# A change to a kernel

A Trainium2 kernel in Tile for eight cores. Each change is traced through the code before it is run; then its result is given, and at the end why.

## The reference

~~~python
import jax, jax.numpy as jnp
from jax import lax
import numpy as np
D_MODEL = 2048
BATCH = 1
SEQ = 256
DEPTH = 2
GRID_W = 64
MLA_HEADS = 8
Q_LORA = 512
KV_LORA = 512
QK_NOPE = 128
QK_ROPE = 64
V_HEAD = 128
ROPE_THETA = 10000.0
Q_BLOCK = 128
NA_HEADS = 8
NA_HEAD_DIM = 128
NA_KH = 8
NA_KW = 16
D_FF = 4 * D_MODEL
EPS = 1e-6
MLA_W = MLA_HEADS * V_HEAD
NA_W = NA_HEADS * NA_HEAD_DIM
IN_WIDTHS = (Q_LORA, KV_LORA, QK_ROPE, NA_W, NA_W, NA_W, D_MODEL, D_MODEL)
IN_SPLITS = tuple(int(v) for v in np.cumsum(IN_WIDTHS)[:-1])
IN_TOTAL = int(sum(IN_WIDTHS))
kernel_name = "hybrid_mla_natten_sqrelu_encoder"
def rmsnorm(x, g):
    xf = x.astype(jnp.float32)
    y = xf * lax.rsqrt(jnp.mean(xf * xf, axis=-1, keepdims=True) + EPS)
    return (y * g.astype(jnp.float32)).astype(x.dtype)
def rope(x, cos, sin):
    x1, x2 = jnp.split(x, 2, axis=-1)
    return jnp.concatenate([x1 * cos - x2 * sin, x2 * cos + x1 * sin], axis=-1)
def mla_attention(q_nope, q_pe, k_nope, k_pe, v):
    B, S, H, _ = q_nope.shape
    nblk = S // Q_BLOCK
    scale = (QK_NOPE + QK_ROPE) ** -0.5
    qn_b = q_nope.reshape(B, nblk, Q_BLOCK, H, QK_NOPE).transpose(1, 0, 2, 3, 4)
    qp_b = q_pe.reshape(B, nblk, Q_BLOCK, H, QK_ROPE).transpose(1, 0, 2, 3, 4)
    def block(args):
        qn, qp = args
        s = (jnp.einsum('bqhd,bkhd->bhqk', qn, k_nope)
             + jnp.einsum('bqhd,bkd->bhqk', qp, k_pe)).astype(jnp.float32) * scale
        p = jax.nn.softmax(s, axis=-1).astype(v.dtype)
        return jnp.einsum('bhqk,bkhd->bqhd', p, v)
    out = lax.map(block, (qn_b, qp_b))
    return out.transpose(1, 0, 2, 3, 4).reshape(B, S, H * V_HEAD)
def neighbourhood_attention(q, k, v, rpb):
    B, S, H, d = q.shape
    rows = S // GRID_W
    kh = min(NA_KH, rows)
    r = jnp.arange(rows)
    row_start = jnp.clip(r - kh // 2, 0, rows - kh)
    row_idx = row_start[:, None] + jnp.arange(kh)[None, :]
    c = jnp.arange(GRID_W)
    col_start = jnp.clip(c - NA_KW // 2, 0, GRID_W - NA_KW)
    col_ok = (c[None, :] >= col_start[:, None]) & (c[None, :] < col_start[:, None] + NA_KW)
    qg = q.reshape(B, rows, GRID_W, H, d)
    kg = k.reshape(B, rows, GRID_W, H, d)[:, row_idx]
    vg = v.reshape(B, rows, GRID_W, H, d)[:, row_idx]
    s = jnp.einsum('brqhd,brikhd->brhqik', qg, kg).astype(jnp.float32) * (d ** -0.5)
    dy = row_idx - r[:, None] + (NA_KH - 1)
    dx = jnp.clip(c[None, :] - c[:, None], -(NA_KW - 1), NA_KW - 1) + (NA_KW - 1)
    bias = rpb.astype(jnp.float32)[:, dy][..., dx]
    bias = bias.transpose(1, 0, 3, 2, 4)
    s = jnp.where(col_ok[:, None, :], s + bias[None], -jnp.inf)
    p = jax.nn.softmax(s.reshape(B, rows, H, GRID_W, kh * GRID_W), axis=-1)
    p = p.reshape(B, rows, H, GRID_W, kh, GRID_W).astype(v.dtype)
    out = jnp.einsum('brhqik,brikhd->brqhd', p, vg)
    return out.reshape(B, S, H * d)
def setup_float32(seed: int = 0) -> dict:
    key = jax.random.key(0)
    ks = jax.random.split(key, 16)
    f32 = jnp.float32
    def w(k, shape, fan_in):
        return jax.random.normal(k, shape, f32) * fan_in ** -0.5
    def gain(k, shape):
        return 1.0 + 0.01 * jax.random.normal(k, shape, f32)
    return {
        "x": jax.random.normal(ks[0], (BATCH, SEQ, D_MODEL), f32),
        "norm_mix": gain(ks[1], (DEPTH, D_MODEL)),
        "w_in": w(ks[2], (DEPTH, D_MODEL, IN_TOTAL), D_MODEL),
        "norm_qa": gain(ks[3], (DEPTH, Q_LORA)),
        "w_uq": w(ks[4], (DEPTH, Q_LORA, MLA_HEADS * (QK_NOPE + QK_ROPE)), Q_LORA),
        "norm_kva": gain(ks[5], (DEPTH, KV_LORA)),
        "w_ukv": w(ks[6], (DEPTH, KV_LORA, MLA_HEADS * (QK_NOPE + V_HEAD)), KV_LORA),
        "rpb": 0.02 * jax.random.normal(ks[7], (DEPTH, NA_HEADS, 2 * NA_KH - 1, 2 * NA_KW - 1), f32),
        "w_o_mla": w(ks[8], (DEPTH, MLA_W, D_MODEL), MLA_W),
        "w_o_na": w(ks[9], (DEPTH, NA_W, D_MODEL), NA_W),
        "w_out": w(ks[10], (DEPTH, D_MODEL, D_MODEL), D_MODEL),
        "norm_mlp": gain(ks[11], (DEPTH, D_MODEL)),
        "w_ff1": w(ks[12], (DEPTH, D_MODEL, D_FF), D_MODEL),
        "w_ff2": w(ks[13], (DEPTH, D_FF, D_MODEL), D_FF),
        "norm_final": gain(ks[14], (D_MODEL,)),
    }
def reference_float32(x, norm_mix, w_in, norm_qa, w_uq, norm_kva, w_ukv, rpb, w_o_mla, w_o_na,
              w_out, norm_mlp, w_ff1, w_ff2, norm_final):
    B, S, _ = x.shape
    pos = jnp.arange(S, dtype=jnp.float32)
    inv_freq = 1.0 / (ROPE_THETA ** (jnp.arange(0, QK_ROPE, 2, dtype=jnp.float32) / QK_ROPE))
    ang = pos[:, None] * inv_freq[None, :]
    cos = jnp.cos(ang).astype(x.dtype)
    sin = jnp.sin(ang).astype(x.dtype)
    for l in range(DEPTH):
        u = rmsnorm(x, norm_mix[l])
        proj = u @ w_in[l]
        c_q, c_kv, k_pe, q_na, k_na, v_na, gate_a, gate_b = jnp.split(proj, IN_SPLITS, axis=-1)
        q = (rmsnorm(c_q, norm_qa[l]) @ w_uq[l]).reshape(B, S, MLA_HEADS, QK_NOPE + QK_ROPE)
        kv = (rmsnorm(c_kv, norm_kva[l]) @ w_ukv[l]).reshape(B, S, MLA_HEADS, QK_NOPE + V_HEAD)
        q_nope, q_pe = q[..., :QK_NOPE], q[..., QK_NOPE:]
        k_nope, v = kv[..., :QK_NOPE], kv[..., QK_NOPE:]
        q_pe = rope(q_pe, cos[:, None, :], sin[:, None, :])
        k_pe = rope(k_pe, cos, sin)
        y_a = mla_attention(q_nope, q_pe, k_nope, k_pe, v) @ w_o_mla[l]
        hs = (B, S, NA_HEADS, NA_HEAD_DIM)
        y_b = neighbourhood_attention(q_na.reshape(hs), k_na.reshape(hs), v_na.reshape(hs), rpb[l]) @ w_o_na[l]
        merged = jax.nn.sigmoid(gate_a) * y_a + jax.nn.sigmoid(gate_b) * y_b
        x = x + merged @ w_out[l]
        h = rmsnorm(x, norm_mlp[l]) @ w_ff1[l]
        x = x + jnp.square(jax.nn.relu(h)) @ w_ff2[l]
    return rmsnorm(x, norm_final)
_drawn_inputs = setup_float32
def setup_float32(seed=0):
    import zlib
    import numpy as np
    out = dict(_drawn_inputs(seed))
    spreads = {}
    factors = {'norm_mix': 8.0,
     'norm_qa': 8.0,
     'norm_kva': 8.0,
     'rpb': 8.0,
     'norm_mlp': 4.886,
     'norm_final': 5.589}
    for name, (base, spread) in spreads.items():
        noise = np.random.default_rng([zlib.crc32(name.encode()), seed]).standard_normal(out[name].shape)
        drawn = base * np.exp(spread * noise) if base else spread * noise
        out[name] = __import__('jax').numpy.asarray(drawn.astype(out[name].dtype))
    for name, factor in factors.items():
        out[name] = (out[name] * factor).astype(out[name].dtype)
    return out
def setup_inputs():
    return {k: jnp.asarray(v).astype(jnp.bfloat16) for k, v in setup_float32(0).items()}
def reference(**inputs):
    out = reference_float32(**{k: v.astype(jnp.float32) for k, v in inputs.items()})
    return jax.tree.map(lambda v: v.astype(jnp.bfloat16), out)
~~~

## The kernel

This version passes the check below. Parts that the changes do not touch are left out, as marked.

~~~python
import numpy as np
import concourse.bass as bass
from concourse import mybir
BF = mybir.dt.bfloat16
HF = mybir.dt.float16
FP = mybir.dt.float32
ALU = mybir.AluOpType
AF = mybir.ActivationFunctionType
AX = mybir.AxisListType
SYNC = (mybir.DependencyClass.Sync, mybir.DependencyReason.SCHED_ONLY)
ALL = ("core_a", "core_b", "hbm")
GROUPS = [list(range(8))]
EPS = 1e-6
D = 2048
S = 256
DEPTH = 2
CHAIN = 3
def input_shard_spec():
    return {
        "w_uq": (None, None, ALL),
        "w_ukv": (None, None, ALL),
        "rpb": (None, ALL, None, None),
        "w_o_mla": (None, None, ALL),
# ... lines 24 to 30 stand in the diff
    inv = (1.0 / (10000.0 ** (np.arange(0, 64, 2, dtype=np.float32) / 64))).astype(np.float32)
    ang = (pos[:, None] * inv[None, :]).astype(np.float32)
    cos, sin = np.cos(ang), np.sin(ang)
    tq = np.concatenate([cos, cos, -sin, sin], axis=1).T
    nat = np.concatenate([cos, sin], axis=1).reshape(2, 128, 64).transpose(1, 0, 2)
# ... lines 36 to 41 left out
    jj = np.zeros((128, 128))
# ... lines 43 to 46 left out
def kernel(tc, ins, outs):
    nc = tc.nc
    out = outs[0]
    with (
        tc.sbuf_pool(name="const", bufs=1) as cst,
        tc.sbuf_pool(name="wts", bufs=1) as wp,
        tc.sbuf_pool(name="act", bufs=1) as ap,
        tc.sbuf_pool(name="tmp", bufs=1) as tp,
# ... lines 55 to 62 stand in the diff
    def sml(shape=(128, 512), dt=FP):
# ... lines 64 to 69 stand in the diff
    vpid = nc.vector.partition_id()
    xn = ap.tile([128, 2, D], BF, name="xn", tag="me")
    xin = ins["x"].rearrange("b (t p) d -> p (b t) d", p=128)
    for t in range(2):
        nc.sync.dma_start(out=xn[:, t], in_=xin[:, t])
# ... lines 75 to 86 stand in the diff
    idf = ctab[:, 448:576]
# ... lines 88 to 99 stand in the diff
        i = nc.sync.dma_start(out=dst, in_=src)
        if len(chain) >= CHAIN:
            tc.add_manual_dep(i.ins, chain[-CHAIN].ins.name, mybir.DependencyInfo(*SYNC), reason="weight stream")
        chain.append(i)
    wcols = {"c": (0, 128), "q": (1088, 128), "k": (2112, 128), "v": (3136, 128), "ga": (4160, 256), "gb": (6208, 256)}
    def load_in(l, names):
# ... lines 106 to 151 stand in the diff
    nc.sync.dma_start(out=xown[:], in_=xin[:, :, bass.ds(pid * 256, 256)])
    load_in(0, ["k", "v"])
    load_up(0)
    load_in(0, ["ga", "gb"])
    load_o(0)
# ... lines 157 to 166 stand in the diff
    def rsqrt_mean(dst, src, n, fac=None):
# ... lines 168 to 174 stand in the diff
        p = sml()
        mm(p[:, 0:128], onesf[:], dg[:], start=True, stop=True)
        nc.scalar.copy(out=dst, in_=p[:, 0:128])
    def sumsq_T(src, n, dst):
        sq = tmp([128, 256], FP, "sq", bufs=2)
        nc.scalar.activation(out=sq[:, 0:n * 128], in_=src, func=AF.Square)
        def fin():
            p = sml()
            for i in range(n):
                mm(p[:, 0:1], sq[:, i * 128:(i + 1) * 128], onesf[:, 0:1], start=(i == 0), stop=(i == n - 1))
            nc.vector.tensor_copy(out=dst, in_=p[:, 0:1])
        return fin
    def send(cc, dst, src, sem):
        inc = cc.remote_dma_broadcast_einops(dst, src, remote_sem=cc.sems[sem], repeat="R p f -> S p R f")
        cc.wait_inc(cc.sems[sem], inc, acquire=[dst])
    def total(dst, src):
        nc.vector.tensor_reduce(out=dst, in_=src.rearrange("p r o -> p (o r)"), axis=AX.X, op=ALU.add)
# ... lines 192 to 219 stand in the diff
        nc.vector.tensor_copy(out=own[:, 4 + 2 * l:6 + 2 * l], in_=gain[:, bass.ds(vpid * 2 + (32 + 16 * l), 2)])
        nc.vector.tensor_copy(out=own[:, 8 + l:9 + l], in_=gain[:, bass.ds(vpid + (64 + 8 * l), 1)])
    nc.vector.tensor_copy(out=jb[:], in_=ctab[:, 576:704])
    nc.gpsimd.dma_start(out=ctab[:, 0:448], in_=tabs[:, 0:448])
    v30 = tmp([30, 127], BF, "v30")
    nc.gpsimd.memset(v30[:], 0.0)
    nc.gpsimd.dma_start(out=v30[:, 48:79], in_=ins["rpb"].rearrange("l h a b -> (l h a) b"))
    skew = nc.dram_tensor("rpb_pad", [30 * 127], BF)
    nc.gpsimd.dma_start(out=skew[:].rearrange("(q f) -> q f", q=30), in_=v30[:])
    bias = cst.tile([128, DEPTH, 2, 4, 64], BF, name="bias")
    for l in range(DEPTH):
        for qy in range(4):
# ... lines 232 to 238 stand in the diff
        for c in range(2):
            nc.tensor.transpose(p[:, t, c], xown[:, t, c * 128:(c + 1) * 128], idb[:])
    nc.vector.tensor_copy(out=xT[:], in_=p[:])
    nc.vector.tensor_tensor(
# ... lines 243 to 254 stand in the diff
        last = l == DEPTH - 1
        def proj(p, wt, o, h):
            u = uk(h)
            for k in range(16):
                mm(p, wt[:, k, o:o + 128], u[:, k], start=(k == 0), stop=(k == 15))
# ... lines 260 to 266 stand in the diff
            ce, c2e, oen, oem = mix_tiles()
            block = tc.collective(replica_groups=GROUPS, shared_outs=[ce[:], c2e[:], oen[:], oem[:]], sems=7)
            cc = block.__enter__()
        def lat(h, cc):
# ... lines 271 to 284 stand in the diff
            proj(ps[:, 0:128], w[nm], 0, h)
            if rb[h] is None:
                nc.scalar.mul(d[:, h], ps[:, 0:128], sc)
            else:
                nc.vector.scalar_tensor_tensor(out=d[:, h], in0=ps[:, 0:128], scalar=sc, in1=rb[h], op0=ALU.mult, op1=ALU.mult)
        def na_v(h):
# ... lines 291 to 309 stand in the diff
                                    in1=r2[:, 0:32].unsqueeze(1).broadcast_to([128, 2, 32]), op=ALU.add)
            return kd
        def k_rope_T(kd, h):
            p = sml((128, 1024), HF)
            nc.tensor.transpose(p[:, 0:128], kd[:].rearrange("p a b -> p (a b)"), idh[:])
            nc.scalar.copy(out=kpe[:, h], in_=p[:, 0:128])
        def gate(g, h, c):
            ps = acc()
            proj(ps[:, 0:128], w["ga" if g == 0 else "gb"], c * 128, h)
            src = ps[:, 0:128]
            if rb[h] is not None:
                gr = tmp([128, 128], FP, "gr", bufs=2)
                nc.vector.tensor_tensor(out=gr[:], in0=src, in1=rb[h], op=ALU.mult)
                src = gr[:]
            nc.scalar.activation(out=th[g][h][:, c], in_=src, func=AF.Tanh, scale=0.5)
        def soft(s, scale, nm, t):
            st = tmp([128, 4], FP, f"st{nm}{t}")
            P = tmp([128, 256], HF, f"P{t}")
            nc.vector.reduce_max(out=st[:, 0:1], in_=s, axis=AX.X)
            if scale is None:
                sc = 1.0
                nc.vector.tensor_scalar(out=st[:, 1:2], in0=st[:, 0:1], scalar1=-1.0, scalar2=None, op0=ALU.mult)
            else:
                sc = scale
# ... lines 334 to 353 left out
        if l == 0:
            f0 = lat(0, cc)
            f1 = lat(1, cc)
            na_qk("q", 0)
            f0()
            na_qk("q", 1)
            f1()
            na_qk("k", 0)
# ... lines 362 to 378 stand in the diff
        for t in H:
            p = acc()
            mm(p[:, 0:256], jb[:], bias[:, l, t].rearrange("p y x -> p (y x)"), start=True, stop=False)
# ... lines 382 to 389 stand in the diff
        vm = tmp([128, 2, 128], HF, "vm")
        scq, pks, skd = [], [], []
        for h in H:
            pk, pq = acc(), sml()
            for j in range(4):
                mm(pq[:, 0:128], uq[:, j, 0:128], ce[:, h, j], start=(j == 0), stop=(j == 3))
            for j in range(4):
                mm(pq[:, 128:256], uq[:, j, 128:256], ce[:, h, j], start=(j == 0), stop=(j == 3))
            for j in range(4):
                mm(pk[:, 0:128], ukv[:, j, 0:128], ce[:, h, 4 + j], start=(j == 0), stop=(j == 3))
            for j in range(4):
                mm(pk[:, 128:256], ce[:, h, 4 + j], ukv[:, j, 128:256], start=(j == 0), stop=(j == 3))
            nc.scalar.copy(out=qnT[:, h], in_=pq[:, 0:128])
# ... lines 403 to 409 stand in the diff
                rsqrt_mean(sn[:], sn[:], 512, rbv[h])
                nc.vector.tensor_scalar(out=sn[:], in0=sn[:], scalar1=rbn[h], scalar2=None, op0=ALU.mult)
            skd.append(bcast_dg(sn[:, 1:2]))
            sq_ = tmp([128, 1], FP, f"scq{h}")
# ... lines 414 to 423 stand in the diff
            nc.vector.tensor_tensor(out=knT[:, h], in0=pks[h][:, 0:128], in1=skb[:], op=ALU.mult)
        op_ = tmp([128, 2, 2, 128], HF, "op")
        PT = [tp_(Pn[t], t) for t in H]
        for t in H:
            pv(PT[t], vn, op_[:, 0, t])
        send(cc, oen[:], op_[:, 0].rearrange("p a b -> p (a b)"), 4)
        pS = []
        for t in H:
            p = acc()
            mm(p[:, 0:256], qpT[:, t], kpe[:].rearrange("p a b -> p (a b)"), start=True, stop=False)
            mm(p[:, 0:256], qnT[:, t], knT[:].rearrange("p a b -> p (a b)"), start=False, stop=True)
            pS.append(p)
# ... lines 436 to 453 stand in the diff
            for c in range(2):
                for j in range(8):
                    mm(ps[:, c * 128:(c + 1) * 128], w["w_o_na"][:, j, c * 128:(c + 1) * 128], oen[:, j, h * 128:(h + 1) * 128],
                       start=(j == 0), stop=(j == 7))
            nc.vector.scalar_tensor_tensor(out=t2[:], in0=th[1][h][:], scalar=1.0, in1=ps[:, 0:256].rearrange("p (c t) -> p c t", c=2),
                                           op0=ALU.add, op1=ALU.mult)
            return t2
        def y_mla(h, t2, cc):
            ps = acc()
# ... lines 463 to 468 left out
            nc.vector.scalar_tensor_tensor(out=t1[:], in0=th[0][h][:], scalar=1.0, in1=ps[:, 0:256].rearrange("p (c t) -> p c t", c=2),
                                           op0=ALU.add, op1=ALU.mult)
            nc.vector.tensor_tensor(out=mg[:], in0=t1[:], in1=t2[:], op=ALU.add)
            send(cc, me[:, h].rearrange("p r c t -> p r (c t)"), mg[:].rearrange("p c t -> p (c t)"), h)
        def w_out(h, cc):
            ps = acc()
            for c in range(2):
                for r in range(8):
# ... lines 477 to 488 stand in the diff
                fin()
                send(cc, se[:, h], sx[:], 4 + h)
            return done
        def ff1(h, cc, hooks):
            for jj in range(4):
                for f in hooks.get(jj, ()):
                    f()
                ps = acc()
                for j2 in range(2):
                    for r in range(8):
# ... lines 499 to 538 stand in the diff
                    for c in range(2):
                        nc.tensor.transpose(p[:, c * 128:(c + 1) * 128], xT[:, t, c], idf)
                    nc.vector.tensor_copy(out=xnat[:, t], in_=p[:, 0:256])
# ... lines 542 to 622 stand in the diff
                    sf = tmp([128, 1], FP, f"sf{t}")
                    sq = tmp([128, 256], FP, "sq", bufs=2)
                    nc.scalar.activation(out=sq[:], in_=xnat[:, t], func=AF.Square, accum_out=sf[:])
# ... lines 626 to 637 stand in the diff
~~~

## The check

Each version is built for the chip and then run in the instruction-level simulator with its race detector on. The run must end, and the outputs must be finite and agree with the reference within bounds. A version can fail by a data race, a semaphore race, a deadlock, NaN or inf, wrong values, a read of memory that it has not written, or a refusal by the build. The simulator fills memory that was never written with NaN and refuses most reads of bytes that still belong to an earlier tile. Tile gives a tile its slot at its first write; tiles of one tag take their slots in the order in which the code first writes them, while other ready work may be reordered; a deadlock over slots is found when the kernel is built.

## Change 1, to the kernel above

~~~diff
--- before.py
+++ after.py
@@ -24,7 +24,7 @@
         "w_o_na": (None, None, ALL),
         "w_out": (None, None, ALL),
         "w_ff1": (None, None, ALL),
-        "w_ff2": (None, None, ALL),
+        "w_ff2": (None, ALL, None),
     }
 def _tables():
     pos = np.arange(S, dtype=np.float32)
@@ -55,8 +55,7 @@
         tc.psum_pool(name="acc", bufs=5) as pa,
         tc.psum_pool(name="sml", bufs=3) as pb,
     ):
-        with tc.manual_schedule(engines={mybir.EngineType.PE}):
-            _body(nc, tc, ins, out, cst, wp, ap, tp, pa, pb)
+        _body(nc, tc, ins, out, cst, wp, ap, tp, pa, pb)
 def _body(nc, tc, ins, out, cst, wp, ap, tp, pa, pb):
     def acc(shape=(128, 512), dt=FP):
         return pa.tile(list(shape), dt, name="acc", tag="acc")
@@ -64,6 +63,9 @@
         return pb.tile(list(shape), dt, name="sml", tag="sml")
     def tmp(shape, dt, name, bufs=1):
         return tp.tile(list(shape), dt, name=name, tag=name, bufs=bufs)
+    E = mybir.EngineType
+    region = tc.manual_schedule(engines={E.PE, E.DVE, E.Activation})
+    region.__enter__()
     mm = nc.tensor.matmul
     pid = nc.sync.partition_id()
     gpid = nc.gpsimd.partition_id()
@@ -75,12 +77,13 @@
     tabs = nc.inline_tensor(_tables(), name="tabs")
     ctab = cst.tile([128, 704], FP, name="ctab")
     nc.scalar.dma_start(out=ctab[:, 448:704], in_=tabs[:, 448:704])
-    grow = cst.tile([80, 128], BF, name="grow")
-    nc.scalar.dma_start(out=grow[0:32], in_=ins["norm_mix"].rearrange("l (k p) -> (l k) p", p=128))
-    nc.gpsimd.dma_start(out=grow[32:64], in_=ins["norm_mlp"].rearrange("l (k p) -> (l k) p", p=128))
+    growa = cst.tile([32, 128], BF, name="growa")
+    growb = cst.tile([48, 128], BF, name="growb")
+    nc.scalar.dma_start(out=growa[:], in_=ins["norm_mix"].rearrange("l (k p) -> (l k) p", p=128))
+    nc.gpsimd.dma_start(out=growb[0:32], in_=ins["norm_mlp"].rearrange("l (k p) -> (l k) p", p=128))
     for l in range(DEPTH):
-        nc.gpsimd.dma_start(out=grow[64 + 8 * l:68 + 8 * l], in_=ins["norm_qa"][l, :].rearrange("(k p) -> k p", p=128))
-        nc.gpsimd.dma_start(out=grow[68 + 8 * l:72 + 8 * l], in_=ins["norm_kva"][l, :].rearrange("(k p) -> k p", p=128))
+        nc.gpsimd.dma_start(out=growb[32 + 8 * l:36 + 8 * l], in_=ins["norm_qa"][l, :].rearrange("(k p) -> k p", p=128))
+        nc.gpsimd.dma_start(out=growb[36 + 8 * l:40 + 8 * l], in_=ins["norm_kva"][l, :].rearrange("(k p) -> k p", p=128))
     tq = ctab[:, 0:256]
     rnat = ctab[:, 256:384].rearrange("p (t f) -> p t f", t=2)
     maskt = ctab[:, 384:448]
@@ -88,12 +91,12 @@
     idh = cst.tile([128, 128], HF, name="idh")
     idb = cst.tile([128, 128], BF, name="idb")
     jb = cst.tile([128, 128], BF, name="jb")
-    nc.vector.tensor_copy(out=idh[:], in_=idf)
-    nc.vector.tensor_copy(out=idb[:], in_=idf)
     onesf = cst.tile([128, 128], FP, name="onesf")
     nc.vector.memset(onesf[:], 1.0)
     mh = cst.tile([128, 4], FP, name="mh")
     nc.vector.memset(mh[:], -0.5)
+    nc.vector.tensor_copy(out=idh[:], in_=idf)
+    nc.vector.tensor_copy(out=idb[:], in_=idf)
     W = [{} for _ in range(DEPTH)]
     chain = []
     def wdma(dst, src):
@@ -106,46 +109,43 @@
         win = ins["w_in"][l].rearrange("(k p) n -> p k n", p=128)
         for nm in names:
             base, n = wcols[nm]
-            wide = 192 if nm == "v" else n
+            wide = 136 if nm == "v" else n
             t = wp.tile([128, 16, wide], BF, name="wi_" + nm, tag="wi_" + nm)
             pieces = 4
             for i in range(pieces):
                 ks = slice(i * 16 // pieces, (i + 1) * 16 // pieces)
                 wdma(t[:, ks, 0:n], win[:, ks, bass.ds(pid * n + base, n)])
             if nm == "v":
-                wdma(t[:, :, 128:192], win[:, :, 1024:1088])
+                wdma(t[:, :, 128:136], win[:, :, bass.ds(pid * 8 + 1024, 8)])
             W[l][nm] = t
     def load_up(l):
         w = W[l]
         uq = wp.tile([128, 4, 256], BF, name="uq", tag="uq")
         s = ins["w_uq"][l].rearrange("(k p) n -> p k n", p=128)
         wdma(uq[:, :, 0:192], s)
-        wdma(uq[:, :, 192:224], s[:, :, 160:192])
-        wdma(uq[:, :, 224:256], s[:, :, 128:160])
         w["uq"] = uq
         w["ukv"] = wp.tile([128, 4, 256], BF, name="ukv", tag="ukv")
         wdma(w["ukv"][:], ins["w_ukv"][l].rearrange("(k p) n -> p k n", p=128))
     def load_o(l):
         w = W[l]
-        to = wp.tile([128, 16, 256], BF, name="ff", tag="ff", bufs=7)
+        to = wp.tile([128, 16, 256], BF, name="ff", tag="ff", bufs=8)
         w["w_o_na"], w["w_o_mla"] = to[:, 0:8], to[:, 8:16]
-        w["w_out"] = wp.tile([128, 16, 256], BF, name="ff", tag="ff", bufs=7)
+        w["w_out"] = wp.tile([128, 16, 256], BF, name="ff", tag="ff", bufs=8)
         for nm, k in (("w_o_na", 8), ("w_o_mla", 8), ("w_out", 16)):
             s = ins[nm][l].rearrange("(k p) n -> p k n", p=128)
             for i in range(k // 4):
                 wdma(w[nm][:, 4 * i:4 * i + 4], s[:, 4 * i:4 * i + 4])
     def load_ff1(l, q):
         s = ins["w_ff1"][l].rearrange("(k p) n -> p k n", p=128)
-        t = wp.tile([128, 16, 256], BF, name="ff", tag="ff", bufs=7)
+        t = wp.tile([128, 16, 256], BF, name="ff", tag="ff", bufs=8)
         for i in range(4):
             wdma(t[:, 4 * i:4 * i + 4], s[:, 4 * i:4 * i + 4, q * 256:(q + 1) * 256])
         W[l].setdefault("ff1", []).append(t)
     def load_ff2(l, q):
-        s = ins["w_ff2"][l].rearrange("(r j p) n -> p j r n", p=128, j=8)
-        t = wp.tile([128, 2, 8, 256], BF, name="ff", tag="ff", bufs=7)
-        for i in range(2):
-            for hh in range(2):
-                wdma(t[:, i, 4 * hh:4 * hh + 4], s[:, 2 * q + i, 4 * hh:4 * hh + 4])
+        s = ins["w_ff2"][l].rearrange("(j p) n -> p j n", p=128)
+        t = wp.tile([128, 8, 512], BF, name="ff", tag="ff", bufs=8)
+        for i in range(4):
+            wdma(t[:, 2 * i:2 * i + 2], s[:, 2 * i:2 * i + 2, q * 512:(q + 1) * 512])
         W[l].setdefault("ff2", []).append(t)
     load_in(0, ["c", "q"])
     xown = ap.tile([128, 2, 256], BF, name="xown", tag="xnat")
@@ -157,10 +157,13 @@
     for q in range(4):
         load_ff1(0, q)
     load_ff2(0, 0)
+    load_ff2(0, 1)
     gain = cst.tile([128, 80], FP, name="gain")
-    p = sml((128, 1024), BF)
-    nc.tensor.transpose(p[:, 0:80], grow[:], idb[0:80, 0:80])
-    nc.vector.tensor_copy(out=gain[:], in_=p[:, 0:80])
+    def gain_T(rows, n, o):
+        p = sml((128, 1024), BF)
+        nc.tensor.transpose(p[:, 0:n], rows[:], idb[0:n, 0:n])
+        nc.vector.tensor_copy(out=gain[:, o:o + n], in_=p[:, 0:n])
+    gain_T(growa, 32, 0)
     gmix = lambda l, c: own[:, 2 * l + c:2 * l + c + 1]
     gmlp = lambda l, c: own[:, 4 + 2 * l + c:5 + 2 * l + c]
     gc = lambda l: own[:, 8 + l:9 + l]
@@ -168,7 +171,7 @@
         nc.vector.tensor_scalar(out=dst, in0=src, scalar1=1.0 / n if fac is None else fac, scalar2=EPS, op0=ALU.mult, op1=ALU.add)
         nc.gpsimd.tensor_tensor(out=dst, in0=dst, in1=mh[:, 0:dst.free_size()], op=ALU.pow)
     def bcast_dg(nat):
-        dg = tmp([128, 128], FP, "dg", bufs=2)
+        dg = tmp([128, 128], FP, "dg", bufs=4)
         nc.vector.tensor_scalar(out=dg[:], in0=idf, scalar1=nat, scalar2=None, op0=ALU.mult)
         return dg
     def bcast_mm(dg, dst):
@@ -192,28 +195,45 @@
     ue = ap.tile([128, 2, 8, 2, 128], HF, name="ue", tag="ue")
     uk = lambda h: ue[:, h].rearrange("p r c t -> p (r c) t")
     xs = ap.tile([128, 2, D], HF, name="xs", tag="xe")
-    for t in range(2):
+    rn = [tmp([128, 1], FP, f"rn{t}") for t in range(2)]
+    def sq_part(t):
         ss = tmp([128, 2], FP, f"ss{t}")
-        rn = tmp([128, 1], FP, f"rn{t}")
         junk = ap.tile([128, D], HF, name="junk", tag="ce")
         CS = 1408
         nc.scalar.activation(out=junk[:, 0:CS], in_=xn[:, t, 0:CS], func=AF.Square, accum_out=ss[:, 0:1])
         nc.vector.scalar_tensor_tensor(out=junk[:, CS:D], in0=xn[:, t, CS:D], scalar=1.0, in1=xn[:, t, CS:D],
                                        op0=ALU.mult, op1=ALU.mult, accum_out=ss[:, 1:2])
-        nc.vector.tensor_tensor(out=rn[:], in0=ss[:, 0:1], in1=ss[:, 1:2], op=ALU.add)
-        rsqrt_mean(rn[:], rn[:], D)
+        return ss
+    def rs_part(t, ss):
+        nc.vector.tensor_tensor(out=rn[t][:], in0=ss[:, 0:1], in1=ss[:, 1:2], op=ALU.add)
+        rsqrt_mean(rn[t][:], rn[t][:], D)
+    def xs_part(t):
         for b in range(2):
             nc.vector.tensor_scalar(out=xs[:, t, b * 1024:(b + 1) * 1024], in0=xn[:, t, b * 1024:(b + 1) * 1024],
-                                    scalar1=rn[:], scalar2=None, op0=ALU.mult)
-        for b in range(2):
-            p = acc((128, 8, 128), HF)
-            for k in range(8):
-                nc.tensor.transpose(p[:, k], xs[:, t, (8 * b + k) * 128:(8 * b + k + 1) * 128], idh[:])
-            nd = 8 if b == 0 else 2
-            nc.vector.tensor_tensor(out=uk(t)[:, 8 * b:8 * b + nd], in0=p[:, 0:nd],
-                                    in1=gain[:, 8 * b:8 * b + nd].unsqueeze(2).broadcast_to([128, nd, 128]), op=ALU.mult)
-            for k in range(8 * b + nd, 8 * b + 8):
-                nc.scalar.activation(out=uk(t)[:, k], in_=p[:, k - 8 * b], func=AF.Copy, scale=gain[:, k:k + 1])
+                                    scalar1=rn[t][:], scalar2=None, op0=ALU.mult)
+    def t_part(t, b):
+        p = acc((128, 8, 128), HF)
+        for k in range(8):
+            nc.tensor.transpose(p[:, k], xs[:, t, (8 * b + k) * 128:(8 * b + k + 1) * 128], idh[:])
+        nd = 8 if b == 0 else 2
+        nc.vector.tensor_tensor(out=uk(t)[:, 8 * b:8 * b + nd], in0=p[:, 0:nd],
+                                in1=gain[:, 8 * b:8 * b + nd].unsqueeze(2).broadcast_to([128, nd, 128]), op=ALU.mult)
+        for k in range(8 * b + nd, 8 * b + 8):
+            nc.scalar.activation(out=uk(t)[:, k], in_=p[:, k - 8 * b], func=AF.Copy, scale=gain[:, k:k + 1])
+    s0 = sq_part(0)
+    rs_part(0, s0)
+    s1 = sq_part(1)
+    xs_part(0)
+    rs_part(1, s1)
+    t_part(0, 0)
+    xs_part(1)
+    t_part(0, 1)
+    t_part(1, 0)
+    t_part(1, 1)
+    region.__exit__(None, None, None)
+    region = tc.manual_schedule(engines={E.PE})
+    region.__enter__()
+    gain_T(growb, 48, 32)
     own = cst.tile([128, 10], FP, name="own")
     for l in range(DEPTH):
         nc.vector.tensor_copy(out=own[:, 2 * l:2 * l + 2], in_=gain[:, bass.ds(vpid * 2 + 16 * l, 2)])
@@ -232,7 +252,7 @@
             base = (l * 15 + 7 - qy) * 127
             v = skew[base:base + 4 * 127]
             src = bass.AP(tensor=v.tensor, offset=v.offset, ap=[[1, 64], [127, 4], [1, 64]])
-            nc.scalar.dma_start(out=bias[64 * (qy % 2):64 * (qy % 2) + 64, l, qy // 2], in_=src)
+            nc.sync.dma_start(out=bias[64 * (qy % 2):64 * (qy % 2) + 64, l, qy // 2], in_=src)
     xT = ap.tile([128, 2, 2, 128], FP, name="xT", tag="xT")
     p = sml((128, 2, 2, 128), BF)
     for t in range(2):
@@ -243,12 +263,14 @@
         out=bias[:].rearrange("p l t y x -> p (l t y) x"),
         in0=bias[:].rearrange("p l t y x -> p (l t y) x"),
         in1=maskt.unsqueeze(1).broadcast_to([128, 16, 64]), op=ALU.add)
+    rin = [None, None]
+    rinv = [None, None]
     rb = [None, None]
     rbn = [None, None]
     rbv = [None, None]
     H = (0, 1)
     def mix_tiles():
-        return (ap.tile([128, 2, 8, 128], HF, name="ce", tag="ce"), ap.tile([128, 2, 8, 1], FP, name="c2e", tag="c2e"),
+        return (ap.tile([128, 2, 8, 128], HF, name="ce", tag="ce"), ap.tile([128, 2, 8, 9], FP, name="c2e", tag="c2e"),
                 ap.tile([128, 8, 256], HF, name="oen", tag="oen"), ap.tile([128, 2, 8, 128], HF, name="oem", tag="oem"))
     for l in range(DEPTH):
         w = W[l]
@@ -260,7 +282,7 @@
         qa = tmp([128, 2, 128], HF, "na0")
         ka = tmp([128, 2, 128], HF, "na1")
         vn = tmp([128, 2, 128], HF, "vn")
-        kp = tmp([128, 2, 64], FP, "kp")
+        c2 = [tmp([128, 9], FP, f"c2{h}") for h in H]
         kpe = tmp([128, 2, 128], HF, "kpe")
         th = [[tmp([128, 2, 128], HF, f"th{g}{h}") for h in H] for g in "ab"]
         if l == 0:
@@ -271,14 +293,9 @@
             ps = acc()
             proj(ps[:, 0:128], w["c"], 0, h)
             cp = tmp([128, 128], HF, f"cp{h}")
-            c2 = tmp([128, 1], FP, f"c2{h}")
             nc.vector.tensor_scalar(out=cp[:], in0=ps[:, 0:128], scalar1=gc(l), scalar2=None, op0=ALU.mult)
             send(cc, ce[:, h], cp[:], 2 * h)
-            fin = sumsq_T(ps[:, 0:128], 1, c2[:])
-            def done():
-                fin()
-                send(cc, c2e[:, h], c2[:], 2 * h + 1)
-            return done
+            return sumsq_T(ps[:, 0:128], 1, c2[h][:, 0:1])
         def na_qk(nm, h):
             d, sc = (qa, 128 ** -0.5) if nm == "q" else (ka, 1.0)
             ps = acc()
@@ -291,19 +308,20 @@
             ps = acc()
             u = uk(h)
             for k in range(16):
-                mm(ps[:, 0:192], u[:, k], w["v"][:, k], start=(k == 0), stop=(k == 15))
+                mm(ps[:, 0:136], u[:, k], w["v"][:, k], start=(k == 0), stop=(k == 15))
             sc = 1.0 if rbn[h] is None else rbn[h]
+            nc.scalar.activation(out=c2[h][:, 1:9], in_=ps[:, 128:136], func=AF.Copy, scale=sc)
             nc.scalar.activation(out=vn[:, h], in_=ps[:, 0:128], func=AF.Copy, scale=sc)
-            nc.scalar.activation(out=kp[:, h], in_=ps[:, 128:192], func=AF.Copy, scale=sc)
+            send(cc, c2e[:, h], c2[h][:], 2 * h + 1)
         def k_rope(h):
             kd = tmp([128, 2, 64], HF, f"kd{h}")
             r1 = tmp([128, 64], FP, "r1")
             r2 = tmp([128, 64], FP, "r2")
-            cosn, sinn = rnat[:, h, 0:32], rnat[:, h, 32:64]
-            nc.vector.tensor_tensor(out=r1[:].rearrange("p (a b) -> p a b", a=2), in0=kp[:, h].rearrange("p (a b) -> p a b", a=2),
-                                    in1=cosn.unsqueeze(1).broadcast_to([128, 2, 32]), op=ALU.mult)
-            nc.vector.tensor_tensor(out=r2[:].rearrange("p (a b) -> p a b", a=2), in0=kp[:, h].rearrange("p (a b) -> p a b", a=2),
-                                    in1=sinn.unsqueeze(1).broadcast_to([128, 2, 32]), op=ALU.mult)
+            four = lambda x: x.rearrange("p (a r i) -> p a r i", a=2, r=4)
+            kp = c2e[:, h, :, 1:9].rearrange("p (a r) i -> p a r i", a=2)
+            for dst, o in ((r1, 0), (r2, 32)):
+                tab = rnat[:, h, o:o + 32].rearrange("p (r i) -> p r i", r=4).unsqueeze(1).broadcast_to([128, 2, 4, 8])
+                nc.vector.tensor_tensor(out=four(dst[:]), in0=kp, in1=tab, op=ALU.mult)
             nc.vector.tensor_tensor(out=kd[:, :, 0:32], in0=r1[:, 0:32].unsqueeze(1).broadcast_to([128, 2, 32]),
                                     in1=r2[:, 32:64].unsqueeze(1).broadcast_to([128, 2, 32]), op=ALU.subtract)
             nc.vector.tensor_tensor(out=kd[:, :, 32:64], in0=r1[:, 32:64].unsqueeze(1).broadcast_to([128, 2, 32]),
@@ -362,17 +380,28 @@
             na_qk("k", 1)
             na_v(0)
             na_v(1)
+            for h in H:
+                rt, rbt = tmp([128, 1], FP, f"rin{h}"), tmp([128, 128], FP, f"rin0{h}")
+                nc.vector.reciprocal(out=rt[:], in_=rn[h][:])
+                bcast_mm(bcast_dg(rn[h][:]), rbt[:])
+                rin[h], rinv[h] = rbt[:], rt[:]
         else:
+            factor, factor_mm = fac
             f0 = lat(0, cc)
+            factor_mm(0, factor(0))
             na_qk("q", 0)
             f0()
-            after_lat()
             na_qk("k", 0)
+            fin_b = res_b()
             na_v(0)
+            gate(0, 0, 0)
+            fin_b()
+            gate(0, 0, 1)
+            gate(1, 0, 0)
             f1 = lat(1, cc)
+            factor_mm(1, factor(1))
             na_qk("q", 1)
             f1()
-            after_q()
             na_qk("k", 1)
             na_v(1)
         pS = []
@@ -382,8 +411,9 @@
             mm(p[:, 0:256], qa[:, t], ka[:].rearrange("p a b -> p (a b)"), start=False, stop=True)
             pS.append(p)
         Pn = [soft(pS[t][:, 0:256], None, "n", t) for t in H]
-        kd = [k_rope(h) for h in H]
         uq, ukv = w["uq"], w["ukv"]
+        nc.vector.tensor_copy(out=uq[:, :, 192:224], in_=uq[:, :, 160:192])
+        nc.vector.tensor_copy(out=uq[:, :, 224:256], in_=uq[:, :, 128:160])
         knT = tmp([128, 2, 128], HF, "knT")
         qnT = tmp([128, 2, 128], HF, "qnT")
         qpT = tmp([128, 2, 128], HF, "qpT")
@@ -403,7 +433,7 @@
             nc.vector.tensor_tensor(out=qpT[:, h], in0=pq[:, 128:256], in1=tq[:, h * 128:(h + 1) * 128], op=ALU.mult)
             pks.append(pk)
             sn = tmp([128, 2], FP, f"sn{h}")
-            nc.vector.tensor_reduce(out=sn[:], in_=c2e[:, h].rearrange("p (g r) o -> p g (r o)", g=2), axis=AX.X, op=ALU.add)
+            nc.vector.tensor_reduce(out=sn[:], in_=c2e[:, h, :, 0].rearrange("p (g r) -> p g r", g=2), axis=AX.X, op=ALU.add)
             if rb[h] is None:
                 rsqrt_mean(sn[:], sn[:], 512)
             else:
@@ -414,10 +444,14 @@
             nc.vector.tensor_scalar(out=sq_[:], in0=sn[:, 0:1], scalar1=192 ** -0.5, scalar2=None, op0=ALU.mult)
             scq.append(sq_[:])
             nc.scalar.activation(out=vm[:, h], in_=pk[:, 128:256], func=AF.Copy, scale=sn[:, 1:2])
-        gate(0, 0, 0)
+        kd = [k_rope(h) for h in H]
+        if l == 0:
+            gate(0, 0, 0)
+            gate(0, 0, 1)
+        else:
+            gate(1, 0, 1)
         for h in H:
             k_rope_T(kd[h], h)
-        gate(0, 0, 1)
         for h in H:
             skb = tmp([128, 128], FP, "skb", bufs=2)
             bcast_mm(skd[h], skb[:])
@@ -436,18 +470,21 @@
         Pm = [soft(pS[t][:, 0:256], scq[t], "m", t) for t in H]
         gate(0, 1, 0)
         gate(0, 1, 1)
-        gate(1, 0, 0)
+        if l == 0:
+            gate(1, 0, 0)
         PT = [tp_(Pm[t], t) for t in H]
         for t in H:
             pv(PT[t], vm, op_[:, 1, t])
             send(cc, oem[:, t], op_[:, 1, t], 5 + t)
-        gate(1, 0, 1)
+        if l == 0:
+            gate(1, 0, 1)
         gate(1, 1, 0)
         block.__exit__(None, None, None)
         me = ap.tile([128, 2, 8, 2, 128], HF, name="me", tag="me")
-        xe = ap.tile([128, 2, 8, 2, 128], BF, name="xe", tag="xe")
+        xe = ap.tile([128, 2, 8, 2, 128], HF, name="xe", tag="xe")
         se = ap.tile([128, 2, 8, 1], FP, name="se", tag="se")
-        he = ap.tile([128, 2, 4, 8, 2, 128], BF, name="he", tag="he")
+        hs = [tmp([128, 8, 128], HF, f"hs{h}") for h in H]
+        yr = [ap.tile([128, 8, 256], HF, name=f"yr{h}", tag=f"yr{h}") for h in H]
         def y_na(h):
             t2 = tmp([128, 2, 128], FP, f"t2{h}")
             ps = acc()
@@ -477,12 +514,12 @@
                     for ci in range(2):
                         mm(ps[:, c * 128:(c + 1) * 128], w["w_out"][:, 2 * r + ci, c * 128:(c + 1) * 128], me[:, h, r, ci],
                            start=(r == 0 and ci == 0), stop=(r == 7 and ci == 1))
-            xg = tmp([128, 2, 128], BF, f"xg{h}")
+            xg = tmp([128, 2, 128], HF, f"xg{h}")
             sx = tmp([128, 1], FP, f"sx{h}")
             nc.vector.scalar_tensor_tensor(out=xT[:, h], in0=ps[:, 0:256].rearrange("p (c t) -> p c t", c=2), scalar=0.5, in1=xT[:, h],
                                            op0=ALU.mult, op1=ALU.add)
-            nc.vector.tensor_scalar(out=xg[:, 0], in0=xT[:, h, 0], scalar1=gmlp(l, 0), scalar2=None, op0=ALU.mult)
-            nc.scalar.activation(out=xg[:, 1], in_=xT[:, h, 1], func=AF.Copy, scale=gmlp(l, 1))
+            for c in range(2):
+                nc.vector.scalar_tensor_tensor(out=xg[:, c], in0=xT[:, h, c], scalar=gmlp(l, c), in1=rin[h], op0=ALU.mult, op1=ALU.mult)
             send(cc, xe[:, h].rearrange("p r c t -> p r (c t)"), xg[:].rearrange("p c t -> p (c t)"), 2 + h)
             fin = sumsq_T(xT[:, h].rearrange("p c t -> p (c t)"), 2, sx[:])
             def done():
@@ -499,40 +536,68 @@
                         for ci in range(2):
                             mm(ps[:, j2 * 128:(j2 + 1) * 128], w["ff1"][jj][:, 2 * r + ci, j2 * 128:(j2 + 1) * 128], xe[:, h, r, ci],
                                start=(r == 0 and ci == 0), stop=(r == 7 and ci == 1))
-                hs = tmp([128, 256], BF, f"hs{jj}")
                 zr = tmp([128, 256], FP, "zr", bufs=2)
-                nc.scalar.activation(out=zr[:], in_=ps[:, 0:256], func=AF.Relu)
-                nc.vector.tensor_tensor(out=hs[:], in0=zr[:], in1=zr[:], op=ALU.mult)
-                send(cc, he[:, h, jj].rearrange("p r a t -> p r (a t)"), hs[:], 6 + 4 * h + jj)
+                nc.scalar.activation(out=zr[:], in_=ps[:, 0:256], func=AF.Relu, scale=0.25)
+                nc.vector.tensor_tensor(out=hs[h][:, 2 * jj:2 * jj + 2].rearrange("p j t -> p (j t)"), in0=zr[:], in1=zr[:], op=ALU.mult)
+        def ff2_part(h, r):
+            ps = acc()
+            wt = w["ff2"][r // 2]
+            o = 256 * (r % 2)
+            if last:
+                for j in range(8):
+                    mm(ps[:, 0:256], hs[h][:, j], wt[:, j, o:o + 256], start=(j == 0), stop=(j == 7))
+            else:
+                for c in range(2):
+                    for j in range(8):
+                        mm(ps[:, c * 128:(c + 1) * 128], wt[:, j, o + c * 128:o + c * 128 + 128], hs[h][:, j],
+                           start=(j == 0), stop=(j == 7))
+            if r % 2:
+                nc.vector.tensor_copy(out=ys[h][:, r], in_=ps[:, 0:256])
+            else:
+                nc.scalar.copy(out=ys[h][:, r], in_=ps[:, 0:256])
+        def exchange(h, cc, sem):
+            inc = cc.remote_dma_broadcast_einops(yr[h][:], ys[h][:], remote_sem=cc.sems[sem], rearrange="R P S F -> S P R F")
+            cc.wait_inc(cc.sems[sem], inc, acquire=[yr[h][:]])
+        def fold(h):
+            ps = acc()
+            for r in range(8):
+                mm(ps[:, 0:256], idh[:], yr[h][:, r], start=(r == 0), stop=(r == 7))
+            return ps
         rm = [tmp([128, 1], FP, f"rm{h}") for h in H]
         rm2 = [tmp([128, 1], FP, f"rm2{h}") for h in H]
         ri = [tmp([128, 1], FP, f"ri{h}") for h in H]
+        ys = [tmp([128, 8, 256], HF, f"ys{h}") for h in H]
+        rf2 = [tmp([128, 128], FP, f"rf2{h}") for h in H] if not last else None
         rmb = [tmp([128, 128], FP, f"rmb{h}") for h in H] if not last else None
         xnat = ap.tile([128, 2, 256], FP, name="xnat", tag="xnat") if last else None
-        with tc.collective(replica_groups=GROUPS, shared_outs=[me[:], xe[:], se[:], he[:]], sems=14) as cc:
+        with tc.collective(replica_groups=GROUPS, shared_outs=[me[:], xe[:], se[:]], sems=6) as cc:
             ta = y_na(0)
             y_mla(0, ta, cc)
             gate(1, 1, 1)
             tb = y_na(1)
             y_mla(1, tb, cc)
-            load_ff2(l, 1)
+            load_ff2(l, 2)
             f0 = w_out(0, cc)
             f1 = w_out(1, cc)
-            load_ff2(l, 2)
+            load_ff2(l, 3)
             if not last:
-                load_in(l + 1, ["c", "ga"])
+                load_in(l + 1, ["c", "q", "k", "v"])
+                load_up(l + 1)
+                load_in(l + 1, ["ga", "gb"])
             dgs = []
             def stats():
                 for h in H:
                     total(rm[h][:], se[:, h])
                     rsqrt_mean(rm[h][:], rm[h][:], D)
-                    nc.vector.tensor_tensor(out=rm2[h][:], in0=rm[h][:], in1=rm[h][:], op=ALU.mult)
+                    nc.vector.tensor_tensor(out=rm2[h][:], in0=rm[h][:], in1=rinv[h], op=ALU.mult)
+                    nc.vector.tensor_scalar(out=rm2[h][:], in0=rm2[h][:], scalar1=rm2[h][:], scalar2=16.0, op0=ALU.mult, op1=ALU.mult)
                     if not last:
                         nc.vector.reciprocal(out=ri[h][:], in_=rm[h][:])
-                        dgs.append(bcast_dg(rm[h][:]))
+                        dgs.append((bcast_dg(rm[h][:]), bcast_dg(rm2[h][:])))
             def rm_bcast():
                 for h in H:
-                    bcast_mm(dgs[h], rmb[h][:])
+                    bcast_mm(dgs[h][0], rmb[h][:])
+                    bcast_mm(dgs[h][1], rf2[h][:])
             def to_nat():
                 for t in H:
                     p = sml()
@@ -542,81 +607,76 @@
             ff1(0, cc, {1: [f0, f1]})
             stats()
             ff1(1, cc, {1: [to_nat] if last else [rm_bcast]})
-        load_ff2(l, 3)
         if not last:
-            load_in(l + 1, ["q", "k", "v"])
-            load_up(l + 1)
-            load_in(l + 1, ["gb"])
             load_o(l + 1)
             load_ff1(l + 1, 0)
+            load_ff1(l + 1, 1)
         se = ap.tile([128, 2, 8, 1], FP, name="se2", tag="se2")
         if not last:
             ue = ap.tile([128, 2, 8, 2, 128], HF, name="ue", tag="ue")
-            fins, pend = [], {}
             ce, c2e, oen, oem = mix_tiles()
-            block = tc.collective(replica_groups=GROUPS, shared_outs=[ue[:], se[:], ce[:], c2e[:], oen[:], oem[:]], sems=11)
+            block = tc.collective(replica_groups=GROUPS, shared_outs=[yr[0][:], yr[1][:], ue[:], se[:], ce[:], c2e[:], oen[:], oem[:]], sems=13)
             cc = block.__enter__()
             def factor(h):
-                rn, rv = tmp([128, 1], FP, f"rbn{h}"), tmp([128, 1], FP, f"rbv{h}")
+                rn, rv, rt = tmp([128, 1], FP, f"rbn{h}"), tmp([128, 1], FP, f"rbv{h}"), tmp([128, 1], FP, f"rin{h}")
                 total(rn[:], se[:, h])
                 rsqrt_mean(rn[:], rn[:], D)
+                nc.vector.reciprocal(out=rt[:], in_=rn[:])
                 nc.vector.tensor_tensor(out=rn[:], in0=rn[:], in1=ri[h][:], op=ALU.mult)
                 dg = bcast_dg(rn[:])
                 nc.vector.tensor_scalar(out=rv[:], in0=rn[:], scalar1=rn[:], scalar2=1.0 / 512, op0=ALU.mult, op1=ALU.mult)
-                rbn[h], rbv[h] = rn[:], rv[:]
+                rbn[h], rbv[h], rinv[h] = rn[:], rv[:], rt[:]
                 return dg
             def factor_mm(h, dg):
                 rbt = tmp([128, 128], FP, f"rb{h}")
                 bcast_mm(dg, rbt[:])
                 rb[h] = rbt[:]
-            for h in H:
-                rmbb = rmb[h][:].unsqueeze(1).broadcast_to([128, 2, 128])
-                ps = acc()
-                n = 0
-                for c in range(2):
-                    for j in range(8):
-                        for r in range(8):
-                            mm(ps[:, c * 128:(c + 1) * 128], w["ff2"][j // 2][:, j % 2, r, c * 128:(c + 1) * 128],
-                               he[:, h, j // 2, r, j % 2], start=(j == 0 and r == 0), stop=(j == 7 and r == 7))
-                        n += 1
-                        if h == 1 and n == 4:
-                            fins[0]()
-                        if h == 1 and n == 13:
-                            factor_mm(0, factor(0))
+                nc.vector.tensor_tensor(out=rmb[h][:], in0=rmb[h][:], in1=rbt[:], op=ALU.mult)
+                rin[h] = rmb[h][:]
+            def residual(h, l=l):
+                ps = fold(h)
                 y = tmp([128, 2, 128], FP, "y")
                 us = tmp([128, 2, 128], HF, f"mg{h}")
                 sx = tmp([128, 1], FP, f"sx{h}")
-                nc.vector.tensor_tensor(out=y[:], in0=ps[:, 0:256].rearrange("p (c t) -> p c t", c=2), in1=rmbb, op=ALU.mult)
-                nc.vector.tensor_tensor(out=y[:], in0=y[:], in1=rmbb, op=ALU.mult)
+                nc.vector.tensor_tensor(out=y[:], in0=ps[:, 0:256].rearrange("p (c t) -> p c t", c=2),
+                                        in1=rf2[h][:].unsqueeze(1).broadcast_to([128, 2, 128]), op=ALU.mult)
                 nc.vector.tensor_tensor(out=xT[:, h], in0=y[:], in1=xT[:, h], op=ALU.add)
                 for c in range(2):
                     nc.vector.scalar_tensor_tensor(out=us[:, c], in0=xT[:, h, c], scalar=gmix(l + 1, c), in1=rmb[h][:],
                                                    op0=ALU.mult, op1=ALU.mult)
                 send(cc, ue[:, h].rearrange("p r c t -> p r (c t)"), us[:].rearrange("p c t -> p (c t)"), 7 + 2 * h)
                 fin = sumsq_T(xT[:, h].rearrange("p c t -> p (c t)"), 2, sx[:])
-                def done(h=h, sx=sx, fin=fin, cc=cc):
+                def done():
                     fin()
                     send(cc, se[:, h], sx[:], 8 + 2 * h)
-                fins.append(done)
-            for q in range(1, 4):
+                return done
+            for r in range(8):
+                ff2_part(0, r)
+            exchange(0, cc, 11)
+            for r in range(8):
+                if r == 4:
+                    fin_a = residual(0)
+                ff2_part(1, r)
+                if r == 6:
+                    fin_a()
+            exchange(1, cc, 12)
+            res_b = lambda: residual(1)
+            fac = (factor, factor_mm)
+            for q in range(2, 4):
                 load_ff1(l + 1, q)
             load_ff2(l + 1, 0)
-            def after_lat():
-                fins[1]()
-            def after_q():
-                factor_mm(1, factor(1))
+            load_ff2(l + 1, 1)
         else:
             gf = tmp([128, 256], BF, "gf")
             nc.gpsimd.dma_start(out=gf[:], in_=ins["norm_final"][bass.ds(gpid * 256, 256)].partition_broadcast(128))
             fe = ap.tile([128, 2, 8, 256], BF, name="fe", tag="ue")
             fin = ap.tile([128, 2, D], BF, name="fin", tag="xe")
-            with tc.collective(replica_groups=GROUPS, shared_outs=[fe[:], se[:]], sems=4) as cc:
-                for t in H:
-                    ps = acc()
-                    for j in range(8):
-                        for r in range(8):
-                            mm(ps[:, 0:256], he[:, t, j // 2, r, j % 2], w["ff2"][j // 2][:, j % 2, r, :],
-                               start=(j == 0 and r == 0), stop=(j == 7 and r == 7))
+            with tc.collective(replica_groups=GROUPS, shared_outs=[yr[0][:], yr[1][:], fe[:], se[:]], sems=6) as cc:
+                for r in range(8):
+                    ff2_part(0, r)
+                exchange(0, cc, 4)
+                def finish(t):
+                    ps = fold(t)
                     nc.vector.scalar_tensor_tensor(out=xnat[:, t], in0=ps[:, 0:256], scalar=rm2[t][:], in1=xnat[:, t],
                                                    op0=ALU.mult, op1=ALU.add)
                     fs = tmp([128, 256], BF, f"fs{t}")
@@ -626,12 +686,19 @@
                     nc.vector.tensor_tensor(out=fs[:], in0=xnat[:, t], in1=gf[:], op=ALU.mult)
                     send(cc, fe[:, t], fs[:], 2 * t)
                     send(cc, se[:, t], sf[:], 2 * t + 1)
+                for r in range(8):
+                    if r == 4:
+                        finish(0)
+                    ff2_part(1, r)
+                exchange(1, cc, 5)
+                finish(1)
             for t in H:
                 rf = tmp([128, 1], FP, f"rf{t}")
                 total(rf[:], se[:, t])
                 rsqrt_mean(rf[:], rf[:], D)
                 fl = fe[:, t].rearrange("p r f -> p (r f)")
-                nc.vector.tensor_scalar(out=fin[:, t, 0:1280], in0=fl[:, 0:1280], scalar1=rf[:], scalar2=None, op0=ALU.mult)
-                nc.scalar.activation(out=fin[:, t, 1280:2048], in_=fl[:, 1280:2048], func=AF.Copy, scale=rf[:])
-                nc.sync.dma_start(out=out[0, t * 128:(t + 1) * 128, 0:1280], in_=fin[:, t, 0:1280])
-                nc.scalar.dma_start(out=out[0, t * 128:(t + 1) * 128, 1280:2048], in_=fin[:, t, 1280:2048])
+                nc.vector.tensor_scalar(out=fin[:, t, 0:1664], in0=fl[:, 0:1664], scalar1=rf[:], scalar2=None, op0=ALU.mult)
+                nc.scalar.activation(out=fin[:, t, 1664:2048], in_=fl[:, 1664:2048], func=AF.Copy, scale=rf[:])
+                nc.sync.dma_start(out=out[0, t * 128:(t + 1) * 128, 0:1664], in_=fin[:, t, 0:1664])
+                nc.scalar.dma_start(out=out[0, t * 128:(t + 1) * 128, 1664:2048], in_=fin[:, t, 1664:2048])
+    region.__exit__(None, None, None)
~~~

### Trace

1. Hunks, in order.
- `w_ff2` is sharded by rows.
- The manual region covers PE, DVE and ACT for the opening, then PE alone.
- `grow` is split into 32 and 48 rows.
- The `idh`/`idb` copies move below the memsets.
- `wi_v` is 136 wide; the `uq` duplicates leave the DMA; `ff` has 8 slots; `ff2` tiles become `[128, 8, 512]`.
- `dg` has 4 slots; the opening norm is split into parts.
- The bias DMA moves to sync; `c2e` is 9 wide and carries k_pe.
- The layer-1 head order is new; `rin`/`rinv` are added.
- `xe` is HF; `he` is replaced by `hs`, `ys`, `yr` and an exchange; semaphore counts become 13, 6 and 6.
- The output split moves to 1664.

2. Opening order on the three engines. Is a cycle possible? DVE runs the memsets, then the `idh`/`idb` copies (which need `ctab` by DMA), then the gain copy, `sq_part(0)`, the `rs_part(0)` add, `sq_part(1)`, `xs_part(0)`. `junk` has one slot, so `sq_part(1)` waits for the ACT and DVE writes of the first junk, both earlier on their queues. `xs_part(0)` needs the pow on GpSimd, which reads `mh` and `rn[0]`, both written earlier. `t_part` holds one `acc` tile at a time. Each wait points backward in program order.

3. Gains. `gain_T(growa, 32, 0)` fills columns 0:32 and `t_part` reads 0:16. `gain_T(growb, 48, 32)` fills 32:80: mlp row 0 lands at 32, and qa of layer l, at row 32+8l, lands at 64+8l. `own` reads `vpid*2+(32+16*l)` and `vpid+(64+8*l)`, so the offsets agree.

4. `ff` slots. Initial tiles: `to`, `w_out`, ff1 0–3, ff2 0–1, eight in all.
- `load_ff2(0,2)` takes the slot of `to`, after `y_mla(1)`.
- `load_ff2(0,3)` takes that of `w_out`, after `w_out(1, cc)`.
- `load_o(1)` and ff1' 0–1 take the four ff1 slots, after `ff1(1, ...)`.
- ff1' 2–3 and ff2' 0–1 take the four ff2 slots, after the last `ff2_part(1, r)`.

In every case the readers stand earlier in PE order, so the sync stream cannot block them. The early `load_in` for "ga" and "gb" comes after `gate(0, 1, 1)` and `gate(1, 1, 1)`, their last readers.

5. Space. `he` gives back 2·4·8·2·128·2 = 32768 bytes and `wi_v` 1792. Added, mainly: one `ff` slot 8192, `yr` 8192, `ys` 8192, `hs` 2048 net, `rf2` 1024, `rin0` 1024, `dg` 1024. The sum falls.

6. k_pe. Core r loads 8 columns at `pid * 8 + 1024`; `proj` accumulates 136 fp32 columns, 544 bytes, inside one bank. `c2[h][:, 1:9]` is written by ACT and column 0 by the `fin` of `sumsq_T`; does the send see both? Layer 0 calls `f0()` and `f1()` before `na_v`; layer 1 calls `f0()` before `na_v(0)` and `f1()` before `na_v(1)`. Both writes precede the send. In `k_rope`, rank = 4a+r gives column 32a+8r+i, matching `four(dst)` and the table's r·8+i. Patterns have at most three free dims, and all operands are SBUF on VectorE. `c2e[:, h, :, 0]` sums ranks 0–3 and 4–7 as before.

7. `uq`. `uq[:, :, 192:224]` gets 160:192 and `224:256` gets 128:160, by DVE, before the `pq` matmuls read 128:256. Source and destination elements are disjoint, so the port-split order of VectorE's 2-port modes does no harm. Tile orders the DMA, copy and matmul by tile access.

8. ff2 arithmetic. `hs[h][:, 2*jj+j2]` is local hidden block j = 2jj+j2; `w_ff2` rows are `(j p)` of the local 1024, under the same `ALL` split as `w_ff1`. For r = 0: tile 0, offset 0; r = 3: tile 1, offset 256; r = 7: tile 3, offset 256. So slot r is columns 256r. "R P S F -> S P R F" sends slot S to core S, and `fold` sums eight sources through the identity. A bf16 weight against an fp16 operand already occurs in `proj`, and an fp16 stationary with bf16 moving in the `ukv` product.

9. Scaling. h' = rin·(x·g·W), so the true h is h'·rm·rinv. Relu with scale 0.25, squared, gives h'²/16; `rm2` = 16·(rm·rinv)². Layer 0: `rinv` is the reciprocal of `rn`, `rin` its broadcast. Layer 1: `rmb` times `rbt` = rm·(rn/rm) = rn, and `rt` = 1/rn. Does fp16 overflow? Layer-0 x grows perhaps eightfold over its start, making h' about 40 in spread; a quarter is 10, and a 5.5-sigma value squared is about 3000, below 65504. Partial ff2 sums are tens.

10. Late closures. `res_b` runs in layer 1 and reads `yr`, `rf2`, `rmb`, `xT`, `ue`, `se`, `cc`; `factor` reads `ri`. These names are rebound only after `block.__exit__`, below the head of layer 1. `l=l` keeps `gmix(1, c)`. `residual(1)` reads `rmb[1]` before `factor_mm(1)` overwrites it, and `residual(0)` runs before `factor_mm(0)`.

11. Layer-1 head. `ue[:, 1]` is sent in `res_b()` before `lat(1)`; `se[:, 1]` in `fin_b()` before `factor(1)`. The gates run (0,0,0), (0,0,1), (1,0,0), (1,0,1), (0,1,·), (1,1,0), (1,1,1): all eight once, and `rb[0]` is set before the first.

12. Small tags. `stats` makes four `dg` tiles before `rm_bcast` frees them: exactly 4 slots, with the `skd` pair freed earlier. `sq` has 2 slots: `lat(0)`, freed by `f0()`; `res_b`, freed by `fin_b()`; `lat(1)`. `pks` holds two `acc` tiles plus at most two gates, under 5. No tag waits on a later instruction.

13. Semaphores. The mix block of layer 1 uses 0–6, 7–10, 11 and 12: 13. The MLP block uses 0–1, 2–3 and 4–5: 6. The last uses 0–3, 4 and 5: 6. Each index is sent once per block, so no wait can be met by another send's increments.

14. Bias DMA on sync: it waits for `skew` from the GpSimd queue, which needs only `v30`. No weight on the sync stream feeds that chain, so the queue move delays at most.

15. In-place `rm2` with `scalar1=rm2[h][:]`: one element per partition, so pointer and stream value are both read before the single write.

16. Nothing found fails. The riskiest new access is the remote write into `yr`, closed by `shared_outs=[yr[0][:], yr[1][:], ...]` and `cc.wait_inc(..., acquire=[yr[h][:]])` ahead of `fold`. The Trainium skill does not say how the builder takes the `rearrange` form, nor the hand-entered region, so some doubt remains. The forecast is a pass.

Verdict before the run: it passes the check (chance of passing: 80 in 100).

### Result

The version passed the check.

## Why change 1 passed

A near version gave wrong values:

~~~text
AssertionError: relative error 1.903854e-01 > 2e-2
assert 0.19038544566513457 < 0.02
~~~

From that version to this one:

~~~diff
--- before.py
+++ after.py
@@ -634,5 +634,5 @@
                 nc.vector.tensor_tensor(out=rmb[h][:], in0=rmb[h][:], in1=rbt[:], op=ALU.mult)
                 rin[h] = rmb[h][:]
-            def residual(h):
+            def residual(h, l=l):
                 ps = fold(h)
                 y = tmp([128, 2, 128], FP, "y")
~~~

The riskiest spot is a function defined in one trip of `for l in range(DEPTH)` and called in the next. `res_b = lambda: residual(1)` is built with l = 0, but `fin_b = res_b()` runs in the layer-1 head, where l is 1. `residual` scales the token half by `gmix(l + 1, c)`, which is `own[:, 2 * l + c:2 * l + c + 1]` of its argument.

`def residual(h, l=l)` fixes l at 0, so columns 2 and 3, layer 1's mix gains, are read. Without the default, `gmix(2, c)` reads columns 4 and 5, which `gmlp(0, c)` addresses: layer 0's MLP gains. `own` has ten columns and these are written, so the read is legal and the fault shows only as wrong values.

The near version differs only in that default, and its run gave relative error 0.190 against 2e-2. `residual(0)` is called while l is 0, so only half 1 takes wrong gains. The deciding rule comes from the code's Python: a closure looks up a loop variable when called, while a default is evaluated at definition. In the earlier kernel the `scalar_tensor_tensor` with `gmix(l + 1, c)` stood directly in the `for h in H` loop, and `done(h=h, sx=sx, fin=fin, cc=cc)` bound what was deferred.

On a chip. No chip run of this version is shown, and a pass in the simulator leaves that open.

The trace in hindsight. The forecast was right. Step 10 decided it: it listed what the deferred `res_b` reads and noted that `l=l` "keeps `gmix(1, c)`", the very line by which the near version differs. The riskiest access named in step 16, the remote write into `yr`, was not that line.

One detail is false: step 6 says that `proj` accumulates the 136 columns, but `proj` takes 128 at a time (`wt[:, k, o:o + 128]`), and it is `na_v` that writes `ps[:, 0:136]`. The 544 bytes inside one bank hold all the same. Step 9's magnitudes for fp16 ("about 40 in spread") are a guess. The result settles, for this check, the doubts of step 16: the builder takes the `rearrange` push and the hand-entered region, and the values stay finite and within bounds.

To carry over. When inline loop code becomes a function that is called in a later trip of the layer loop, list every outer name it reads and compare each one's value at the call with its value at definition, the layer index included.
